# A change to a kernel

A Trainium2 kernel in raw Bass. Each change is traced through the code before it is run; then its result is given, and at the end why.

## The inputs

From the reference program:

~~~python
D_MODEL = 1024
BATCH = 1
SEQ = 1024
DEPTH = 2
CTX_LEN = 256
GRID_W = 64
D_BRANCH = D_MODEL // 2
N_EVEN = (DEPTH + 1) // 2
N_ODD = DEPTH // 2
POOL_WINDOWS = (2, 4, 8, 16)
POOL_GROUP = D_BRANCH // len(POOL_WINDOWS)
SHORT_CONV_W = 3
RWKV_HEAD = 64
RWKV_HEADS = D_BRANCH // RWKV_HEAD
D_DECAY_LORA = 32
D_AAA_LORA = 32
D_GATE_LORA = 96
CONF_CONV_W = 31
EVEN_IN = 6 * D_BRANCH
ODD_IN = 8 * D_BRANCH
NORM_EPS = 1e-6
LNX_EPS = 64e-5
CONF_LN_EPS = 1e-5
_first_inputs = first_inputs
_narrow_inputs = first_inputs
DEPTH_2 = 1
N_ATT_HEADS = 8
ATT_HEAD_DIM = 64
ATT_WIDTH = N_ATT_HEADS * ATT_HEAD_DIM
KV_LATENT = 128
IDX_HEADS = 4
IDX_DIM = 64
TOPK_MAX = 256
Q_BLOCK = 128
N_MLP_GROUPS = 8
MLP_GROUP_DIM = 64
MLP_WIDTH = N_MLP_GROUPS * MLP_GROUP_DIM
CHUNK = 128
MIX_WIDTH = ATT_WIDTH + MLP_WIDTH
D_FF = 2816
DEEPNORM_ALPHA = float((2 * DEPTH_2) ** 0.25)
DEEPNORM_BETA = float((8 * DEPTH_2) ** -0.25)
LN_EPS = 1e-5
_first_inputs_2 = second_inputs
def setup_inputs(seed=0):
    out = dict(first_inputs(seed))
    for name, value in second_inputs(seed + 1).items():
        if name != "x":
            out[name + "_2"] = value
    return out
def setup_inputs(seed=0):
    import zlib
    import numpy as np
    out = dict(_drawn_inputs(seed))
    spreads = {}
    factors = {'kv_norm_g_2': 2.745}
    for name, (base, spread) in spreads.items():
        noise = np.random.default_rng([zlib.crc32(name.encode()), seed]).standard_normal(out[name].shape)
        drawn = base * np.exp(spread * noise) if base else spread * noise
        out[name] = __import__('jax').numpy.asarray(drawn.astype(out[name].dtype))
    for name, factor in factors.items():
        out[name] = (out[name] * factor).astype(out[name].dtype)
    return out
~~~

## The kernel

This version passes the check below. Parts that the changes do not touch are left out, as marked.

~~~python
from contextlib import ExitStack, contextmanager
import itertools
import concourse.bass as bass
import numpy as np
from concourse import mybir
P = 128
D = 1024
KD = D // P
SEQ = 1024
CTX = 256
T = SEQ + CTX
DB = 512
JB = DB // P
LINE = 64
PAD_T = SEQ + 2 + CTX
# ... lines 16 to 27 left out
HALF = 64
# ... lines 29 to 42 left out
        self.base = 0
# ... lines 44 to 63 left out
def program(nc, A):
# ... lines 65 to 69 left out
    dram = lambda name, shape: nc.dram_tensor(name, shape, fp32)
# ... lines 71 to 73 left out
    scan_in = dram("scan_in", [8, JB, P, PAD_T])
# ... lines 75 to 79 left out
    S_R, S_K, S_V, S_KK, S_LD0, S_A0, S_LD1, S_A1 = range(8)
    with root:
        def sb(ctx, name, shape):
            return ctx.enter_context(nc.sbuf_tensor(name, shape, fp32))
        def sem(name):
            return Sem(nc, root, name)
        def two_views(ctx, name, shape, dtypes=(fp32, fp32r)):
            at = -(-nc.sbuf_base // 32) * 32
            first = ctx.enter_context(nc.sbuf_tensor(name, shape, dtypes[0]))
            return first, nc.alloc_sbuf_tensor_at(name + "_again", shape, dtypes[1], offset=at)
        PS = root.enter_context(nc.psum_tensor("PS", [P, 8 * 512], fp32))
        def bank(b, n=512, at=0):
            return PS[:, b * 512 + at:b * 512 + at + n]
# ... lines 93 to 100 left out
        def v(name, j=0, n=1):
            return vec[:, VCOL[name] + j:VCOL[name] + j + n]
        dve_step, act_step, pool_step = sem("dve_step"), sem("act_step"), sem("pool_step")
# ... lines 104 to 108 left out
        stored = [sem(f"stored{s}") for s in range(2)]
        w_high = [sem(f"w_high{s}") for s in range(2)]
        w_low = [sem(f"w_low{s}") for s in range(2)]
        parts_ready = sem("parts_ready")
        high_ready = sem("high_ready")
# ... lines 114 to 123 left out
            def _(pool):
                for q in credited:
                    pool.sem_inc(q.h, 1)
                    q.base += 1
                for e, i in EPS.items():
                    nc.gpsimd.memset(epsc[:, i:i + 1], e).then_inc(pool_step.h, 1)
                nc.gpsimd.memset(avg[:, :], 1.0 / D).then_inc(pool_step.h, 1)
        pool_step.base += 5
        STAT_BANKS = (6, 7, 2)
        squared, summed, totalled = sem("squared"), sem("summed"), sem("totalled")
        class Totals:
# ... lines 135 to 155 left out
            def add(self, dve, gi, n):
                t, w = self.span(gi)
                acc = self.acc[:, t:t + w]
                if self.squares:
                    dve.wait_ge(squared.h, squared.base + gi * KD + n + 1)
                if n == 0:
                    nc.vector.tensor_copy(acc, self.tile(gi, 0)).then_inc(summed.h, 1)
                else:
                    dve.wait_ge(summed.h, summed.base + gi * (KD - 1) + n)
                    nc.vector.tensor_tensor(acc, acc, self.tile(gi, n), ALU.add).then_inc(summed.h, 1)
            def reduce(self, pe, gi):
                n = KD - 1
                t0, _ = self.span(gi)
                pe.wait_ge(summed.h, summed.base + (gi + 1) * n)
# ... lines 170 to 172 left out
                if self.squares:
                    pe.wait_ge(squared.h, squared.base + (gi + 1) * KD)
                for c in self.groups[gi]:
                    t, w = self.chunks[c]
                    nc.tensor.matmul(bank(STAT_BANKS[c], w), avg[:, :], self.tile(gi, n)[:, t - t0:t - t0 + w], start=False,
                                     stop=True).then_inc(totalled.h, 1)
# ... lines 179 to 187 left out
        class Parts:
            def __init__(self, ctx, name, kt, width):
                self.high = ctx.enter_context(nc.sbuf_tensor(f"{name}_high", [P, kt, width], fp32r))
                self.low = ctx.enter_context(nc.sbuf_tensor(f"{name}_low", [P, kt, width], fp32r))
        def high_part(out, x):
            return nc.scalar.activation(out, x, ACT.Copy)
        def low_part(out, x, high):
            return nc.vector.tensor_tensor(out, x, high.bitcast(fp32), ALU.subtract)
        class Weights:
            def __init__(self, ctx, name, kt):
                self.raw, self.raw_rest = two_views(ctx, f"{name}_raw", [P, 2, kt, P])
                self.high = ctx.enter_context(nc.sbuf_tensor(f"{name}_wh", [P, 2, kt, P], fp32r))
# ... lines 200 to 203 left out
            def cut_high(self, act, n, s, kt=None):
                act.wait_ge(w_loaded[s].h, w_loaded[s].base + n * 16 + 16)
                act.wait_ge(tile_done[s].h, tile_done[s].base + n)
                high_part(self.high[:, s, 0:kt], self.raw[:, s, 0:kt]).then_inc(w_high[s].h, 1)
            def cut_low(self, dve, n, s, kt=None):
                dve.wait_ge(w_high[s].h, w_high[s].base + n + 1)
                low_part(self.low[:, s, 0:kt], self.raw[:, s, 0:kt], self.high[:, s, 0:kt]).then_inc(w_low[s].h, 1)
# ... lines 211 to 236 left out
        rstd_ready, scaled, var_summed = sem("rstd_ready"), sem("scaled"), sem("var_summed")
        VAR_BANKS = (2, 5)
        class Cut:
# ... lines 240 to 255 left out
            def on_act(self, act, cs):
                for c in cs:
                    t, w = self.chunks[c]
                    for k in range(self.kt):
                        self.await_rows(act, c, k)
                        high_part(self.parts.high[:, k, t:t + w], self.src[:, k, t:t + w]).then_inc(high_ready.h, 1)
            def on_dve(self, dve, cs):
                for c in cs:
                    t, w = self.chunks[c]
                    for k in range(self.kt):
                        dve.wait_ge(high_ready.h, high_ready.base + self.count(c, k))
                        low_part(self.parts.low[:, k, t:t + w], self.src[:, k, t:t + w],
                                 self.parts.high[:, k, t:t + w]).then_inc(parts_ready.h, 1)
# ... lines 269 to 286 left out
        class Norm(Cut):
# ... lines 288 to 383 left out
            def invert(self, dve, c):
# ... lines 385 to 387 left out
                nc.vector.reciprocal(rstd, rstd).then_inc(rstd_ready.h, 1)
            def scale(self, dve, c, ks):
# ... lines 390 to 393 left out
                for k in ks:
                    nc.vector.scalar_tensor_tensor(self.t(c, k), xT[:, k, t:t + w], self.gain(k, c), self.std[:, c, 0:w],
                                                   ALU.mult, ALU.mult).then_inc(scaled.h, 1)
# ... lines 397 to 404 left out
            def on_act(self, act):
                for c, (t, w) in enumerate(self.chunks):
# ... lines 407 to 409 left out
                    for k in range(KD):
                        act.wait_ge(scaled.h, self.at(scaled) + self.count(c, k))
# ... lines 412 to 416 left out
                        ins.then_inc(high_ready.h, 1)
# ... lines 418 to 420 left out
            def low(self, dve, c, k):
                t, w = self.chunks[c]
                dve.wait_ge(high_ready.h, high_ready.base + self.count(c, k))
# ... lines 424 to 429 left out
                ins.then_inc(parts_ready.h, 1)
# ... lines 431 to 446 left out
            def early_act(self, act, i, total):
# ... lines 448 to 452 left out
                elif i == 9:
                    act.wait_ge(totalled.h, total + 1)
                    self.root(act, 0)
            def early_dve(self, dve, i, total):
                if self.centre and i == 8:
                    dve.wait_ge(totalled.h, total + 1)
# ... lines 459 to 467 left out
            def on_pool(self, pool):
                if not self.in_place or self.bias is None:
                    return
                for c, (t, w) in enumerate(self.chunks):
                    for k in range(KD):
                        pool.wait_ge(parts_ready.h, parts_ready.base + self.count(c, k))
                        x = xT[:, k, t:t + w]
                        nc.gpsimd.tensor_scalar(x, x, self.bias(k, c), None, ALU.add).then_inc(pool_step.h, 1)
            def await_bias(self, dve, k):
                if self.in_place and self.bias is not None:
                    dve.wait_ge(pool_step.h, pool_step.base + self.count(len(self.chunks) - 1, k))
# ... lines 479 to 485 left out
        def combine_stage(name, ring, w_dram, rhs, chunks, groups, update, squares, norm, primed, following, cut=Cut):
            items = [(gi, m) for gi in range(len(groups)) for m in range(KD)]
            n_items = len(items)
            with ExitStack() as ctx:
# ... lines 490 to 493 left out
                with nc.Block(name) as block:
                    @block.sync
                    def _(sp):
                        for i, (gi, m) in enumerate(items):
                            if i >= 2 or not primed:
                                ring.load(sp, i // 2, i % 2, w_dram[m])
                            if i == 1:
                                head.on_sp(sp)
                        load_following(ring, sp, n_items, following)
                    @block.scalar
                    def _(act):
                        def finish(i):
                            gi, m = items[i]
                            if squares:
                                act.wait_ge(evacuated[i % 2].h, evacuated[i % 2].base + i // 2 + 1)
                                totals.square(act, gi, m)
                        steps = in_turn(n_items, lambda i: ring.cut_high(act, i // 2, i % 2), finish, primed, following)
                        head.lead_act(act)
                        next(steps)
                        head.on_act(act, [0])
                        for i, _ in enumerate(steps):
                            if i == 1:
                                head.on_act(act, range(1, len(chunks)))
                            norm.early_act(act, i, totalled.base)
# ... lines 518 to 540 left out
                    def _(pe):
# ... lines 542 to 546 left out
                        for i, (gi, m) in enumerate(items):
# ... lines 548 to 550 left out
                            for c in groups[gi]:
                                t, w = chunks[c]
                                def ready(k):
                                    pe.wait_ge(parts_ready.h, parts_ready.base + head.count(c, k))
# ... lines 555 to 572 left out
        def deepnorm_update(m, t, w, at, alpha=ALPHA):
            x = xT[:, m, t:t + w]
            return nc.vector.scalar_tensor_tensor(x, x, alpha, PS[:, at:at + w], ALU.mult, ALU.add)
        def in_e_stage(ring, parts, head, following):
# ... lines 577 to 601 left out
            with ExitStack() as ctx:
# ... lines 603 to 614 left out
                with nc.Block("in_e") as block:
                    @block.sync
                    def _(sp):
# ... lines 618 to 621 left out
                        for m in range(n_tiles + 3):
# ... lines 623 to 628 left out
                            if m == 3:
                                sp.wait_ge(parts_ready.h, all_cut)
# ... lines 631 to 639 left out
                    def _(pool):
                        nc.gpsimd.memset(pad[:, :], 0.0).then_inc(pool_step.h, 1)
                    @block.tensor
                    def _(pe):
                        def product(m, c):
# ... lines 645 to 650 left out
                            def ready(k):
                                pe.wait_ge(parts_ready.h, parts_ready.base + head.count(c, k))
# ... lines 653 to 680 left out
                    def _(act):
# ... lines 682 to 704 left out
                        act.wait_ge(parts_ready.h, all_cut)
# ... lines 706 to 712 left out
                    def _(dve):
# ... lines 714 to 723 left out
                        def finish(m):
# ... lines 725 to 729 left out
                            if q == U:
                                if i == 0:
                                    dve.wait_ge(pool_step.h, pool_step.base + 1)
# ... lines 733 to 790 left out
                        dve.wait_ge(parts_ready.h, all_cut)
# ... lines 792 to 816 left out
            pool_step.base += 1
# ... lines 818 to 823 left out
        def mix_stage(u_first):
            NH = 2 * JB
            COPIES = 64 + NH
            KK_W = -(-PAD_T // 3)
            KK_CHUNKS = [(c * KK_W, min(KK_W, PAD_T - c * KK_W)) for c in range(3)]
# ... lines 829 to 853 stand in the diff
                    return (zin[:, 1, 0:SEQ], sq[:, 0, 0:SEQ], sq[:, 2, 0:SEQ], u_first[:, 2, 0:SEQ])[j]
                def zv(j):
# ... lines 856 to 861 stand in the diff
                side = (kk_items(0) + two_items("gate", 0) + kk_items(1) + two_items("gate", 1) + kk_items(2)
                        + two_items("gate", 2) + two_items("bonus", 0) + kk_items(3) + two_items("gate", 3)
                        + two_items("bonus", 1) + two_items("bonus", 2) + two_items("bonus", 3))
                side_at = {item: n for n, item in enumerate(side)}
                def side_bank(n, w):
                    return bank(4 + n % 4, w)
                def side_chunk(kind, c):
                    return (KK_CHUNKS if kind == "kk" else MAIN_CHUNKS)[c]
                def row_end(kind, j):
                    return side_at[kind, j, 2 if kind == "kk" else 1] + 1
# ... lines 872 to 880 stand in the diff
                lo_stored = [sem(f"mx_lo_stored{k}").h for k in range(4)]
                LOUT = (S_LD0, S_LD1, S_A0, S_A1)
                with nc.Block("mix") as block:
                    @block.sync
                    def _(sp):
                        def load_row(to, which, j):
                            sp.dma_start(to, scan_in[which, j][:, 0:SEQ]).then_inc(rv_in[j].h, 16)
                        def store_rates(j):
                            for n in range(2):
                                sp.wait_ge(M["pair_ready"], 12 * j + 10 + 2 * n)
                                for d in range(2):
                                    sp.dma_start(scan_in[LOUT[2 * n + d], j], lout[:, (j % 2) * 4 + 2 * n + d, :])\
# ... lines 893 to 899 stand in the diff
                        def store_bonus(j):
                            sp.wait_ge(M["side_used"], row_end("bonus", j))
                            sp.dma_start(bonus_o[j], zv(j)).then_inc(bon_stored[j % 2].h, 16)
                        sp.dma_start(low1[:, :, :], A["low1"]).then_inc(loaded.h, 16)
# ... lines 904 to 914 stand in the diff
                            sp.wait_ge(q.h, q.base)
                        sp.dma_start(gz[:, 0], gate_in[0]).then_inc(gz_in[0][0].h, 16)
# ... lines 917 to 922 left out
                        sp.wait_ge(M["kk_summed"], JB)
# ... lines 924 to 937 left out
                        store_gate(3)
                        store_bonus(1)
# ... lines 940 to 952 stand in the diff
                            act.wait_ge(u_in[j].h, u_in[j].base + 16)
                            for n in range(3):
                                mu = (3 + n) * 4 + j
                                nc.scalar.activation(um[:, n, j, :], u_row(j)[:, 1:PAD_T + 1], ACT.Copy,
                                                     scale=mu_rest[:, mu:mu + 1]).then_inc(M["rested"], 1)
                        def square(j):
                            act.wait_ge(k_in[j].h, 16)
                            if j >= 3:
                                act.wait_ge(M["kk_summed"], j - 2)
                            nc.scalar.activation(sq[:, j % 3, :], zk[:, j, :], ACT.Square, scale=v("k_k", j))\
                                .then_inc(M["kk_squared"], 1)
                        def pair(i):
                            j, n, c = pairs[i]
                            t, w = PAD_CHUNKS[c]
                            act.wait_ge(M["pair_done"], 2 * i + 2)
                            if j >= 2 and c == 0:
                                act.wait_ge(lo_stored[j % 2 * 2 + n], 32 * (j // 2))
                                act.wait_ge(bon_made.h, bon_made.base + j - 1)
                            for d in range(2):
                                nc.scalar.activation(lout[:, (j % 2) * 4 + 2 * n + d, t:t + w], bank(2 * n + d, w), ACT.Sigmoid,
                                                     bias=v(("w0", "a0")[n], d * 4 + j)).then_inc(M["pair_ready"], 1)
                        def bonus_part(j):
# ... lines 975 to 977 left out
                            if j >= 2:
                                act.wait_ge(M["side_done"], row_end("bonus", j - 2))
# ... lines 980 to 984 left out
                        rest(2)
                        square(1)
# ... lines 987 to 996 stand in the diff
                                .then_inc(M["hid_g_ready"], 1)
                        for j in range(JB):
                            for i in range(6 * j, 6 * j + 6):
                                pair(i)
# ... lines 1001 to 1003 left out
                    def _(dve):
# ... lines 1005 to 1007 left out
                        for j in range(JB):
# ... lines 1009 to 1011 left out
                            nc.vector.tensor_tensor(nb[:, j % 2, :], u_row(j)[:, 0:PAD_T], u_row(j)[:, 2:PAD_T + 2], ALU.add)\
                                .then_inc(M["nb_ready"], 1)
                            dve.wait_ge(M["nb_ready"], j + 1)
                            for n in range(3):
                                mu = (3 + n) * 4 + j
                                o = um[:, n, j, :]
# ... lines 1018 to 1029 stand in the diff
                            dve.wait_ge(rv_in[j].h, 32)
                            link(nc.vector.scalar_tensor_tensor(x, lout[:, j % 2 * 4 + 2, 0:SEQ], v("k_a", j), x, ALU.mult,
                                                                ALU.add))
                            link(nc.vector.tensor_tensor(x, x, zk[:, j, 0:SEQ], ALU.mult))
# ... lines 1034 to 1045 stand in the diff
                                    ins = nc.vector.tensor_tensor(x, x, side_bank(n, w), ALU.mult)
                                ins.then_inc(M["side_used"], 1)
                        def gated_rows(j):
# ... lines 1049 to 1053 left out
                        dve.wait_ge(M["low_done"], 4)
                        scaled_rows("kk", 0)
                        gated_rows(0)
                        scaled_rows("kk", 1)
                        bonus(0)
                        gated_rows(1)
                        scaled_rows("kk", 2)
# ... lines 1061 to 1063 left out
                        scaled_rows("kk", 3)
# ... lines 1065 to 1072 left out
                    def _(pe):
                        def low_rank(j):
                            pe.wait_ge(M["mixed"], 3 * j + 3)
                            for c, (t, w) in enumerate(PAD_CHUNKS):
                                for n in range(2):
                                    lo = HALF * n
                                    last = nc.tensor.matmul(PS[lo:lo + HALF, t:t + w], low1[:, j, lo:lo + HALF],
                                                            um[:, n, j, t:t + w], start=j == 0, stop=j == JB - 1,
                                                            skip_group_check=True)
                                    if j == JB - 1 and c == 2:
                                        last.then_inc(M["low_done"], 1)
                            for c, (t, w) in enumerate(MAIN_CHUNKS):
                                last = nc.tensor.matmul(bank(HID_GATE_BANKS[c])[0:96], low1_g[:, j, :],
                                                        um[:, 2, j, t:t + w], start=j == 0, stop=j == JB - 1,
                                                        skip_group_check=True)
                                if j == JB - 1:
                                    last.then_inc(M["low_done"], 1)
                        def squares_summed(j):
                            pe.wait_ge(M["kk_squared"], j + 1)
                            for c, t in enumerate(KK_FROM):
                                at, end = 32 * c, min(32 * c + 32, COPIES)
                                last = nc.tensor.matmul(bank(KK_BANK, KK_W)[at:end], heads_in[:, j, at:end],
                                                        sq[:, j % 3, t:t + KK_W], start=j == 0, stop=j == JB - 1,
                                                        skip_group_check=True)
                            last.then_inc(M["kk_summed"], 1)
                        def pair(i):
                            j, n, c = pairs[i]
# ... lines 1100 to 1109 stand in the diff
                            t, w = side_chunk(kind, c)
                            if n >= 4:
# ... lines 1112 to 1118 stand in the diff
                            else:
                                pe.wait_ge(bon_made.h, bon_made.base + j + 1)
                                ins = nc.tensor.matmul(side_bank(n, w), head_ones[:, :], bon(j)[:, t:t + w], start=True, stop=True)
                            ins.then_inc(M["side_done"], 1)
# ... lines 1123 to 1148 stand in the diff
                q.base += 16
            for q in gz_stored + bon_stored:
                q.base += 16 * (JB // 2)
            for q in (bon_part, bon_made):
                q.base += JB
        def scan_stage():
# ... lines 1155 to 1168 left out
            with ExitStack() as ctx:
# ... lines 1170 to 1199 left out
                scan_stored, scan_in_sem = stored[0], slot_in[0]
# ... lines 1201 to 1208 left out
                def two_banks(b, w=512):
                    return PS[:, b * 512:(b + 2) * 512].rearrange("p (b n) -> p b n", b=2)[:, :, 0:w]
# ... lines 1211 to 1215 left out
                with nc.Block("scan") as block:
                    @block.sync
                    def _(sp):
                        sp.dma_start(reset[:, :, :], A["reset"]).then_inc(reset_in.h, 16)
                        flat_in = scan_in[:].rearrange("a j p t -> p (a j) t")
# ... lines 1221 to 1225 left out
                        def load_turn(fwd, bwd, transposed=None, products=None):
                            for d, (lo, at, t) in enumerate(((4, S_LD0, fwd), (10, S_LD1, bwd))):
                                load_first(lo, at, 1, t, ld_in[d])
                            for n, (lo, count, at, d) in enumerate(PIECES):
                                if transposed and n < 3:
                                    sp.wait_ge(S["transposed"], transposed + 2 * n + 2)
                                elif products is not None:
# ... lines 1233 to 1253 left out
                    def _(dve):
                        link = Link(dve, dve_step)
                        r, k_, vv, kk, ld, aa = range(6)
                        def decays(g, p, ds):
                            if g == 0:
                                dve.wait_ge(reset_in.h, reset_in.base + 16)
                                dve.wait_ge(pool_step.h, pool_step.base + 1)
# ... lines 1261 to 1290 left out
                        def operands(g, p):
                            if g:
                                dve.wait_ge(scan_in_sem.h, g * LOADS + scan_in_sem.base)
                            else:
                                dve.wait_ge(pool_step.h, pool_step.base + 4)
# ... lines 1296 to 1408 left out
                    def _(act):
# ... lines 1410 to 1425 left out
                        def identities():
                            act.wait_ge(loaded.h, loaded.base + 16)
                            act.wait_ge(pool_step.h, pool_step.base + 2)
# ... lines 1429 to 1494 left out
                    def _(pool):
# ... lines 1496 to 1504 left out
                        for n, x in enumerate((plog[:, :, :, :, :, :], LMB[:, :, :, :], LMK[:, :, :, :], ST[:, :, :, :])):
                            nc.gpsimd.memset(x, 0.0).then_inc(pool_step.h, 1)
# ... lines 1507 to 1676 left out
        def rwkv_out_stage(yT, ring, following):
            OF, OB, BON, GZ = range(4)
            NH = 2 * JB
# ... lines 1680 to 1683 left out
            with ExitStack() as ctx:
# ... lines 1685 to 1690 left out
                heads_in = sb(ctx, "ro_heads_in", [P, JB, NH])
                heads_out = sb(ctx, "ro_heads_out", [NH, JB, P])
                heads_in_place = sem("ro_heads")
                with nc.Block("rwkv_out") as block:
                    @block.sync
                    def _(sp):
                        for j in range(JB):
                            for n in (OF, OB):
                                sp.dma_start(tin[:, j, n], scan_out[n][:, j]).then_inc(row_in[j].h, 16)
                            if j == 0:
                                sp.dma_start(head_ones[:, :], A["head_ones"]).then_inc(heads_in_place.h, 16)
                                sp.dma_start(heads_in[:, :, :], A["heads_in"]).then_inc(heads_in_place.h, 16)
                                sp.dma_start(heads_out[:, :, :], A["heads_out"]).then_inc(heads_in_place.h, 16)
                        load_following(ring, sp, 0, following)
                        for j in range(JB):
                            for n, src in ((BON, bonus_o[j]), (GZ, gate_o[j])):
                                sp.dma_start(tin[:, j, n], src).then_inc(side_in[j // 2].h, 16)
                        sp.dma_start(yT[:, JB:2 * JB, :], conf_out[:].rearrange("j p t -> p j t")).then_inc(loaded.h, 16)
                    @block.tensor
                    def _(pe):
# ... lines 1711 to 1718 left out
                        def squares_summed(j):
                            pe.wait_ge(rows_kept.h, rows_kept.base + 2 * j + 2)
                            for c, (t, w) in enumerate(MAIN_CHUNKS):
                                last = nc.tensor.matmul(bank(4 + c)[0:NH], heads_in[:, j, :], sq[:, j % 2, t:t + w],
                                                        start=j == 0, stop=j == JB - 1, skip_group_check=True)
                            last.then_inc(heads_summed.h, 1)
# ... lines 1725 to 1738 left out
                    def _(dve):
# ... lines 1740 to 1749 left out
                        for c, (t, w) in enumerate(MAIN_CHUNKS):
                            dve.wait_ge(std_done.h, std_done.base + c + 1)
                            nc.vector.reciprocal(rstd[:, t:t + w], rstd[:, t:t + w]).then_inc(rstd_ready.h, 1)
# ... lines 1753 to 1764 left out
                    def _(act):
                        for j in range(JB):
                            act.wait_ge(rows_centred.h, rows_centred.base + j + 1)
                            rows = PS[:, j % 2 * 1024:j % 2 * 1024 + SEQ]
                            if j >= 2:
                                act.wait_ge(heads_summed.h, heads_summed.base + j - 1)
                            nc.scalar.activation(sq[:, j % 2], rows, ACT.Square).then_inc(rows_kept.h, 1)
                            nc.scalar.activation(o[:, j], rows, ACT.Copy, scale=v("lnx_g", j)).then_inc(rows_kept.h, 1)
                        for m in range(2):
                            ring.cut_high(act, 0, m)
                        act.wait_ge(heads_summed.h, heads_summed.base + JB)
                        for c, (t, w) in enumerate(MAIN_CHUNKS):
                            nc.scalar.activation(rstd[:, t:t + w], bank(4 + c)[0:NH], ACT.Sqrt, scale=1.0 / 64,
                                                 bias=eps_col(64e-5)[0:NH]).then_inc(std_done.h, 1)
                        act.wait_ge(loaded.h, loaded.base + 16)
# ... lines 1780 to 1828 left out
                    def _(sp):
                        for m in range(2, n_tiles):
                            ring.load(sp, m // 2, m % 2, A["in_o"][tiles[m][0]])
                        for m, (tile, kind, j) in enumerate(tiles):
                            if kind == "plain" and j < U_AHEAD:
                                sp.wait_ge(stored[m % 2].h, stored[m % 2].base + 16 * (stores_ahead(m) + 1))
                                sp.dma_start(u_first[:, j], u_pad[j]).then_inc(landed[j].h, 16)
                    @block.gpsimd
                    def _(pool):
                        nc.gpsimd.memset(zpad[:, :, 0:1], 0.0)
                        nc.gpsimd.memset(zpad[:, :, SEQ + 1:SEQ + 3], 0.0)
                        nc.gpsimd.memset(zpad[:, :, PAD_T + 1:PAD_T + 2], 0.0).then_inc(pool_step.h, 1)
# ... lines 1841 to 2606 left out
        def mixer_stage(mT, ring, head, following):
            NQ, NH = SEQ // P, 8
# ... lines 2609 to 2634 left out
            with ExitStack() as mixer:
# ... lines 2636 to 2729 left out
                        def _(pool):
                            head.on_pool(pool)
# ... lines 2732 to 2970 left out
                def heads_out(j):
# ... lines 2972 to 3016 left out
                    def _(sp):
                        sp.dma_start(causal[:, P:2 * P], A["later"]).then_inc(S["a_loaded"], 16)
                        sp.dma_start(xT[0:NH, 4:6, SEQ:T], A["heads_out"].rearrange("h (k j) t -> h k (j t)", k=2))\
                            .then_inc(S["a_loaded"], 16)
                        sp.wait_ge(S["a_keys"], NH // 2)
                        load_following(ring, sp, 0, following)
# ... lines 3023 to 3105 left out
                    def _(pool):
                        nc.gpsimd.memset(causal[:, 0:P], 0.0)
                        nc.gpsimd.memset(one_row[:, :], 1.0).then_inc(S["a_filled"], 1)
# ... lines 3109 to 3277 left out
                    def _(sp):
                        def load_ada(n):
                            ks = slice(n * pair_k, (n + 1) * pair_k)
                            sp.dma_start(ada[:, ks], A["ada_first"][:, ks]).then_inc(ada_in[n].h, 16)
                        sp.dma_start(vec[:, :], A["vecs"]).then_inc(consts_in.h, 16)
                        sp.dma_start(xT[:, :, SEQ:T], A["ctx"]).then_inc(ctx_in.h, 16)
                        for n in range(PIECES):
                            ks = slice(n * pair_k, (n + 1) * pair_k)
                            sp.dma_start(xT[:, ks, 0:SEQ], A["x"][:, ks]).then_inc(x_in[n].h, 16)
                        load_ada(0)
                        load_ada(1)
                        sp.dma_start(ident[:, :], A["ident"]).then_inc(ident_in.h, 16)
                        for m in range(2):
                            ring.load(sp, 0, m, first_tiles[m])
                        load_ada(2)
                        load_ada(3)
                    @block.scalar
                    def _(act):
                        act.wait_ge(consts_in.h, consts_in.base + 16)
                        nc.scalar.activation(cs[:, :, :], vec[:, VCOL["c"]:VCOL["c"] + 2 * KD].rearrange("p (w k) -> p w k", w=2),
                                             ACT.Silu).then_inc(act_step.h, 1)
                        act.wait_ge(ctx_in.h, ctx_in.base + 16)
                        for n in range(KD):
                            if n % pair_k == 0:
                                act.wait_ge(x_in[n // pair_k].h, x_in[n // pair_k].base + 16)
                            totals.square(act, 0, n)
                        for m in range(2):
                            ring.cut_high(act, 0, m)
                        act.wait_ge(totalled.h, totalled.base + len(ALL_CHUNKS))
                        norm.lead_act(act)
                        act.wait_ge(rows_made.h, rows_made.base + 1)
                        nc.scalar.activation(mod_rows[:, :], bank(ROWS_BANK), ACT.Copy).then_inc(rows_kept.h, 1)
# ... lines 3310 to 3410 left out
    before = (i[:, None] < i[None, :])
# ... lines 3412 to 3416 left out
    for at in (0, 32, 64):
# ... lines 3418 to 3484 left out
    A = {n: nc.dram_tensor("in_" + n, x.shape, fp32, kind="ExternalInput").ap() for n, x in a.items()}
# ... lines 3486 to 3490 left out
~~~

## The check

Each version is built for the chip and then run in the instruction-level simulator with its race detector on. The run must end, and the outputs must be finite and agree with the reference within bounds. A version can fail by a data race, a semaphore race, a deadlock, NaN or inf, wrong values, a read of memory that it has not written, or a refusal by the build. The simulator fills memory that was never written with NaN and refuses most reads of bytes that still belong to an earlier tile.

## Change 1, to the kernel above

~~~diff
--- before.py
+++ after.py
@@ -829,25 +829,26 @@
             KK_FROM = [min(t, PAD_T - KK_W) for t, w in KK_CHUNKS]
             HID_GATE_BANKS, KK_BANK = (3, 7), 6
             with ExitStack() as ctx:
-                um = sb(ctx, "um", [P, 3, JB, PAD_T])
+                um, um_r = two_views(ctx, "um", [P, 3, JB, PAD_T])
                 zin = sb(ctx, "zin", [P, 2, PAD_T + 2])
                 nb = sb(ctx, "nb", [P, 2, PAD_T])
                 zk = sb(ctx, "mx_k", [P, JB, PAD_T])
                 sq = sb(ctx, "kk_sq", [P, 3, PAD_T])
-                nrm = sb(ctx, "kk_norm", [COPIES, KK_W])
-                hid = sb(ctx, "hid", [P, PAD_T])
+                nrm, nrm_rest = two_views(ctx, "kk_norm", [COPIES, KK_W])
+                nrm_high = ctx.enter_context(nc.sbuf_tensor("kk_norm_high", [COPIES, KK_W], fp32r))
                 hid_g = sb(ctx, "hid_g", [96, SEQ])
                 gz = sb(ctx, "gz", [P, JB, SEQ])
                 bonus_at = sb(ctx, "bonus_at", [P, JB])
                 head_ones = sb(ctx, "head_ones", [P, P])
                 low1 = sb(ctx, "low1", [P, JB, P])
                 low1_g = sb(ctx, "low1_g", [P, JB, 96])
-                low2 = sb(ctx, "low2", [P, DB])
                 low2_g = sb(ctx, "low2_g", [96, DB])
                 heads_in = sb(ctx, "heads_in", [P, JB, COPIES])
-                heads_out = sb(ctx, "heads_out", [COPIES, JB, P])
+                heads_out, heads_out_r = two_views(ctx, "heads_out", [COPIES, JB, P])
+                low2_high = ctx.enter_context(nc.sbuf_tensor("low2_high", [P, 4, DB], fp32r))
+                low2_raw, low2_rest = two_views(ctx, "low2", [P, 4, DB])
                 lout = um[:, 0:2].rearrange("p n j t -> p (n j) t")
-                kkr = um[:, 2]
+                hid, kkr = um_r[:, 2, 0:2], um[:, 2, 2:4]
                 def u_row(j):
                     return u_first[:, j] if j < U_AHEAD else zin[:, 0]
                 def zr(j):
@@ -856,6 +857,9 @@
                     return (zin[:, 0, 0:SEQ], sq[:, 1, 0:SEQ], u_first[:, 0, 0:SEQ], u_first[:, 1, 0:SEQ])[j]
                 def bon(j):
                     return nb[:, j % 2, 0:SEQ]
+                tanh = nb[0:HALF, 1, :]
+                low2_in, heads_in_in = summed, totalled
+                low2_cut, hid_cut = high_ready, parts_ready
                 pairs = [(j, n, c) for j in range(JB) for c in range(3) for n in range(2)]
                 kk_items = lambda j: [("kk", j, c) for c in range(3)]
                 two_items = lambda kind, j: [(kind, j, c) for c in range(2)]
@@ -872,9 +876,10 @@
                 k_in = [sem(f"mx_k_in{j}") for j in range(JB)]
                 rv_in = [sem(f"mx_rv_in{j}") for j in range(JB)]
                 names = ("placed", "rested", "nb_ready", "mixed", "low_done", "hid_ready", "hid_g_ready", "kk_squared",
-                         "kk_summed", "kk_root", "kk_inverse", "side_done", "side_used", "kk_stored", "pair_done",
+                         "kk_summed", "kk_root", "kk_inverse", "side_done", "side_used", "pair_done",
                          "pair_ready", "bonus_placed")
                 u_in, gz_stored, bon_stored = landed, slot_free, stored
+                kk_stored = (squared, scaled)
                 gz_in = [(slot_in[0], 16), (slot_in[1], 16), (landed[0], 32), (landed[1], 32)]
                 bon_part, bon_made = std_done, norm_done
                 M = {n: sem("mx_" + n).h for n in names}
@@ -893,7 +898,7 @@
                                         .then_inc(lo_stored[j % 2 * 2 + n], 16)
                         def store_kk(j):
                             sp.wait_ge(M["side_used"], row_end("kk", j))
-                            sp.dma_start(scan_in[S_KK, j], kkr[:, j, :]).then_inc(M["kk_stored"], 16)
+                            sp.dma_start(scan_in[S_KK, j], kkr[:, j % 2, :]).then_inc(kk_stored[j % 2].h, 16)
                         def store_gate(j):
                             sp.wait_ge(M["side_used"], row_end("gate", j))
                             sp.dma_start(gate_o[j], gz[:, j]).then_inc(gz_stored[j % 2].h, 16)
@@ -904,11 +909,15 @@
                         sp.dma_start(low1_g[:, :, :], A["low1_g"]).then_inc(loaded.h, 16)
                         sp.dma_start(zk[:, 0], scan_in[S_K, 0]).then_inc(k_in[0].h, 16)
                         sp.dma_start(zin[:, 0], u_pad[3]).then_inc(u_in[3].h, 16)
-                        sp.dma_start(heads_in[:, :, :], A["heads_in_3"]).then_inc(M["placed"], 16)
+                        sp.dma_start(heads_in[:, :, :], A["heads_in_3"]).then_inc(heads_in_in.h, 16)
                         for j in range(1, JB):
                             sp.dma_start(zk[:, j], scan_in[S_K, j]).then_inc(k_in[j].h, 16)
                         sp.dma_start(heads_out[:, :, :], A["heads_out_3"]).then_inc(M["placed"], 16)
-                        sp.dma_start(low2[:, :], A["low2"]).then_inc(M["placed"], 16)
+                        sp.wait_ge(pool_step.h, pool_step.base + 1)
+                        by_rank = A["low2"].rearrange("(n d r) m -> d r n m", n=2, d=2)
+                        for d in range(2):
+                            for at in (32 * d, HALF + 32 * d):
+                                sp.dma_start(low2_raw[at:at + 32, d::2, :], by_rank[d]).then_inc(low2_in.h, 16)
                         sp.dma_start(low2_g[:, :], A["low2_g"]).then_inc(M["placed"], 16)
                         sp.dma_start(head_ones[:, :], A["head_ones"]).then_inc(M["placed"], 16)
                         for q in stored:
@@ -940,13 +949,19 @@
                         store_rates(3)
                         for j in (2, 3):
                             store_bonus(j)
-                        sp.wait_ge(M["kk_stored"], 16 * JB)
+                        for q in kk_stored:
+                            sp.wait_ge(q.h, q.base + 16 * (JB // 2))
                         for q in lo_stored:
                             sp.wait_ge(q, 32 * JB // 2)
                         for q in gz_stored:
                             sp.wait_ge(q.h, q.base + 16 * (JB // 2))
                         for q in bon_stored:
                             sp.wait_ge(q.h, q.base + 16)
+                    @block.gpsimd
+                    def _(pool):
+                        for q in stored:
+                            pool.wait_ge(q.h, q.base)
+                        nc.gpsimd.memset(low2_raw[:, :, :], 0.0).then_inc(pool_step.h, 1)
                     @block.scalar
                     def _(act):
                         def rest(j):
@@ -987,10 +1002,14 @@
                         rest(3)
                         square(2)
                         square(3)
+                        act.wait_ge(low2_in.h, low2_in.base + 64)
+                        high_part(low2_high[:, :, :], low2_raw[:, :, :]).then_inc(low2_cut.h, 1)
                         act.wait_ge(M["kk_summed"], JB)
                         nc.scalar.activation(nrm[:, :], bank(KK_BANK, KK_W)[0:COPIES], ACT.Sqrt).then_inc(M["kk_root"], 1)
                         act.wait_ge(M["low_done"], 2)
-                        nc.scalar.activation(hid[0:HALF, :], PS[0:HALF, 0:PAD_T], ACT.Tanh).then_inc(M["hid_ready"], 1)
+                        for out in (tanh, hid[0:HALF, 0, :]):
+                            nc.scalar.activation(out, PS[0:HALF, 0:PAD_T], ACT.Tanh).then_inc(M["hid_ready"], 1)
+                        high_part(hid[HALF:P, 1, :], PS[HALF:P, 0:PAD_T]).then_inc(M["hid_ready"], 1)
                         for c, (t, w) in enumerate(MAIN_CHUNKS):
                             act.wait_ge(M["low_done"], 3 + c)
                             nc.scalar.activation(hid_g[:, t:t + w], bank(HID_GATE_BANKS[c])[0:96], ACT.Sigmoid)\
@@ -1018,12 +1037,18 @@
                                 dve.wait_ge(M["rested"], 3 * j + n + 1)
                                 nc.vector.scalar_tensor_tensor(o, nb[:, j % 2, :], mu_half[:, mu:mu + 1], o, ALU.mult,
                                                                ALU.add).then_inc(M["mixed"], 1)
+                        dve.wait_ge(low2_cut.h, low2_cut.base + 1)
+                        low_part(low2_rest[:, :, :], low2_raw[:, :, :], low2_high[:, :, :]).then_inc(hid_cut.h, 1)
                         dve.wait_ge(M["kk_root"], 1)
                         nc.vector.tensor_scalar(nrm[:, :], nrm[:, :], 1e-12, None, ALU.max).then_inc(M["kk_root"], 1)
                         dve.wait_ge(M["kk_root"], 2)
-                        nc.vector.reciprocal(nrm[:, :], nrm[:, :]).then_inc(M["kk_inverse"], 1)
-                        dve.wait_ge(M["low_done"], 2)
-                        nc.vector.tensor_copy(hid[HALF:P, :], PS[HALF:P, 0:PAD_T]).then_inc(M["hid_ready"], 1)
+                        link(nc.vector.reciprocal(nrm[:, :], nrm[:, :]))
+                        link(nc.vector.tensor_copy(nrm_high[:, :], nrm[:, :]))
+                        low_part(nrm_rest[:, :], nrm[:, :], nrm_high[:, :]).then_inc(M["kk_inverse"], 1)
+                        dve.wait_ge(M["hid_ready"], 2)
+                        low_part(hid[HALF:P, 0, :], tanh, hid[0:HALF, 0, :]).then_inc(hid_cut.h, 1)
+                        dve.wait_ge(M["hid_ready"], 3)
+                        low_part(hid[0:HALF, 1, :], PS[HALF:P, 0:PAD_T], hid[HALF:P, 1, :]).then_inc(hid_cut.h, 1)
                         def bonus(j):
                             x = bon(j)
                             dve.wait_ge(bon_part.h, bon_part.base + j + 1)
@@ -1034,12 +1059,15 @@
                             nc.vector.scalar_tensor_tensor(x, x, v("r_k", j), zr(j), ALU.mult, ALU.mult)\
                                 .then_inc(bon_made.h, 1)
                         def scaled_rows(kind, j):
+                            if kind == "kk" and j >= 2:
+                                q = kk_stored[j % 2]
+                                dve.wait_ge(q.h, q.base + 16)
                             for c in range(3 if kind == "kk" else 2):
                                 n = side_at[kind, j, c]
                                 t, w = side_chunk(kind, c)
                                 dve.wait_ge(M["side_done"], n + 1)
                                 if kind == "kk":
-                                    ins = nc.vector.scalar_tensor_tensor(kkr[:, j, t:t + w], zk[:, j, t:t + w], v("k_k", j),
+                                    ins = nc.vector.scalar_tensor_tensor(kkr[:, j % 2, t:t + w], zk[:, j, t:t + w], v("k_k", j),
                                                                          side_bank(n, w), ALU.mult, ALU.mult)
                                 else:
                                     x = (gz[:, j] if kind == "gate" else zv(j))[:, t:t + w]
@@ -1100,10 +1128,10 @@
                             t, w = PAD_CHUNKS[c]
                             if i >= 2:
                                 pe.wait_ge(M["pair_ready"], 2 * i - 2)
-                            for d in range(2):
-                                at = 64 * n + 32 * d
-                                nc.tensor.matmul(bank(2 * n + d, w), low2[at:at + 32, j * P:j * P + P],
-                                                 hid[at:at + 32, t:t + w], start=True, stop=True)\
+                            for q in (2 * n, 2 * n + 1):
+                                x = hid[:, n, t:t + w]
+                                nc.tensor.matmul(bank(q, w), low2_high[:, q, j * P:j * P + P], x, start=True, stop=False)
+                                nc.tensor.matmul(bank(q, w), low2_rest[:, q, j * P:j * P + P], x, start=False, stop=True)\
                                     .then_inc(M["pair_done"], 1)
                         def side_product(kind, j, c):
                             n = side_at[kind, j, c]
@@ -1112,7 +1140,9 @@
                                 pe.wait_ge(M["side_used"], n - 3)
                             if kind == "kk":
                                 at = slice(32 * c, 32 * c + NH)
-                                ins = nc.tensor.matmul(side_bank(n, w), heads_out[at, j, :], nrm[at, KK_W - w:KK_W], start=True, stop=True)
+                                for x in (nrm_high, nrm_rest):
+                                    ins = nc.tensor.matmul(side_bank(n, w), heads_out_r[at, j, :], x[at, KK_W - w:KK_W],
+                                                           start=x is nrm_high, stop=x is nrm_rest)
                             elif kind == "gate":
                                 ins = nc.tensor.matmul(side_bank(n, w), low2_g[:, j * P:j * P + P], hid_g[:, t:t + w],
                                                        start=True, stop=True)
@@ -1123,26 +1153,36 @@
                         pe.wait_ge(loaded.h, loaded.base + 32)
                         low_rank(0)
                         low_rank(1)
-                        pe.wait_ge(M["placed"], 80)
+                        pe.wait_ge(heads_in_in.h, heads_in_in.base + 16)
                         squares_summed(0)
+                        squares_summed(1)
                         low_rank(2)
-                        squares_summed(1)
                         squares_summed(2)
                         squares_summed(3)
                         low_rank(3)
+                        pe.wait_ge(M["placed"], 48)
                         pe.wait_ge(M["kk_inverse"], 1)
                         for c in range(2):
                             side_product("kk", 0, c)
-                        pe.wait_ge(M["hid_ready"], 2)
+                        pe.wait_ge(hid_cut.h, hid_cut.base + 2)
                         pair(0)
                         side_product("kk", 0, 2)
+                        pe.wait_ge(hid_cut.h, hid_cut.base + 3)
+                        pair(1)
                         pe.wait_ge(M["hid_g_ready"], 2)
                         for n, item in enumerate(side[3:]):
-                            i = n + 1
+                            i = n + 2
                             if i < len(pairs):
                                 pair(i)
                             side_product(*item)
             loaded.base += 32
+            pool_step.base += 1
+            low2_in.base += 64
+            for q in kk_stored:
+                q.base += 16 * (JB // 2)
+            heads_in_in.base += 16
+            low2_cut.base += 1
+            hid_cut.base += 3
             for n, q in enumerate(u_in):
                 q.base += 32 if n < 2 else 16
             for q in slot_in:
~~~

### Trace

1. The diff, hunk by hunk.
 - Allocations: `um` gains the view `um_r`. `nrm` gains `nrm_rest` and `nrm_high`. `hid` and `low2` as buffers go. `heads_out_r`, `low2_high`, and `low2_raw`/`low2_rest` arrive. `hid` becomes `um_r[:, 2, 0:2]` and `kkr` becomes `um[:, 2, 2:4]`.
 - Names: `tanh = nb[0:HALF, 1, :]`; `summed`, `totalled`, `high_ready`, `parts_ready`, `squared`, `scaled` are reused as semaphores.
 - SP: kk stores from two slots; `heads_in` on its own semaphore; four low2 loads after a Pool memset; new tail waits.
 - Pool: a memset of `low2_raw`.
 - ACT: the low2 high part, two Tanh outputs, and a Copy of `PS[HALF:P, 0:PAD_T]`.
 - DVE: low2 low part, the nrm split, two hid low parts, kk slot waits.
 - PE: pairs with high and rest weights, kk product in two halves, new order of `squares_summed(1)`, new waits, and `pair(1)` moved ahead.
 - Base updates at the end.

2. Space. `hid` (5128 B) and `low2` (2048 B) leave; `low2_high` and `low2_raw` (8192 B each) and `nrm_high` (428·4 = 1712 B) arrive. Growth is about 10.9 KB per partition. The resident total depends on allocations left out, so it cannot be formed.

3. Do the low2 blocks hold the right rows? `by_rank[d]` has shape [32, 2, 512]; `low2_raw[at:at + 32, d::2, :]` has the same shape, with q = d and d+2. For q = 2n+d, ranks r sit at partitions 32d+r and 64+32d+r, and the rest is zero from the memset. `hid[:, 0]` holds tanh high at 0..63 and its rest at 64..127; `hid[:, 1]` holds high at 64..127 and rest at 0..63. The contraction over 128 partitions gives weight·(high+rest), so the algebra is right.

4. Is the memset ordered with the loads? Pool increments `pool_step` on the memset; SP runs `sp.wait_ge(pool_step.h, pool_step.base + 1)` before the four loads. ACT waits `low2_in.base + 64`, the full 4·16. The Trainium skill's DMA page says only a full count shows landing; 64 is full. `pool_step.base += 1` follows for the scan.

5. Does `placed` still count correctly? It had five loads, 80. Now `heads_out`, `low2_g` and `head_ones` remain: 48, matching `pe.wait_ge(M["placed"], 48)`. `heads_in` is covered by `heads_in_in.base + 16` before `squares_summed(0)`.

6. Can moving `squares_summed(1)` before `low_rank(2)` block? It needs `kk_squared` 2, from `square(1)` on ACT, which waits `k_in[1]` and has no `kk_summed` wait for j < 3. `square(3)` needs `kk_summed` 1, given by `squares_summed(0)`. No cycle appears here.

7. Aliases in `um[:, 2]`. `hid` overwrites the gate mixes of j = 0, 1, read by the gate matmuls of `low_rank(0)` and `low_rank(1)`. ACT writes after `low_done` 2, reached inside `low_rank(3)`; matmuls complete in program order, so those reads are over. `kkr` covers j = 2, 3 and DVE waits `low_done` 4.
 `tanh` lies in `nb[:, 1]`, last read for `mixed` 12, which `low_rank(3)` awaited. That write is ordered too.

8. kk slots. `scaled_rows("kk", 2)` waits `kk_stored[0]` base+16, the store of j = 0; j = 3 waits the store of j = 1. Each semaphore ends at base+32 as SP's tail waits. The SP order of the middle stores is left out.

9. The hid cuts in order on DVE. `hid_cut` takes its increments thus: +1 after `low2_rest`; +2 after `low_part(hid[HALF:P, 0, :], tanh, hid[0:HALF, 0, :])`; +3 after `low_part(hid[0:HALF, 1, :], PS[HALF:P, 0:PAD_T], hid[HALF:P, 1, :])`. The third instruction reads PSUM partitions 64..127, columns 0..1281: banks 0, 1 and part of 2. ACT's Copy of the same region signals `hid_ready` 3, and DVE waits on that between increments 2 and 3.

10. What does PE do at base+2? `pe.wait_ge(hid_cut.h, hid_cut.base + 2)` then `pair(0)`. `pairs[0]` is j=0, n=0, c=0, so q runs over 0 and 1: the matmuls write `bank(0, w)` and `bank(1, w)`, all 128 partitions, with start=True.
 Does anything make PE wait for the third cut or ACT's Copy first? `kk_inverse` comes earlier on DVE than either. `placed` is DMA. The `hid_cut.base + 3` wait stands after `pair(0)` and `side_product("kk", 0, 2)`. Nothing orders them.
 So PE overwrites banks 0 and 1 while DVE may still read, or not yet have read, the second hidden half there. The removed wait `hid_ready` 2 used to cover both evacuations. `pair(0)` needs only `hid[:, 0]` as an operand, but its output lands on the source of `hid[:, 1]`.
 The Trainium skill's PSUM page says a TensorE write against a VectorE or ScalarE access in the same bank and quadrant is a collision, and asks for a guard by bank.

11. Timing. After increment 2 DVE has only the wait for `hid_ready` 3 ahead of a 1282-column PSUM read, about 1.3 µs at one element per cycle. PE is released by the same increment. Overlap on quadrants 2 and 3 is expected, and the missing edge exists on any schedule.

12. `pair(1)` is n=1, c=0, writing banks 2 and 3. `HID_GATE_BANKS` is (3, 7), so bank 3 holds the gate hidden rows, partitions 0..95, which ACT's Sigmoid reads for `hid_g`. PE waits `hid_g_ready` 2 only after `pair(1)`. Formerly `pair(1)` came inside the loop, after that wait. `hid_cut` +3 implies ACT's Copy, which precedes the Sigmoid on ACT, but not the Sigmoid itself. That is a second unordered write against a read.

13. Remaining places. `nrm_rest` subtracts in place over `nrm` after `link` steps, then `kk_inverse`. The kk chunk widths 428, 428, 426 fit one bank. Both DVE inputs of each hid cut start in the same partition quadrant, and only one comes from PSUM.

14. Weighing. The weights, counts and aliases hold as far as printed. Two PSUM hazards stay open: `pair(0)` on banks 0 and 1 against ACT's Copy and the third hid cut, met first, and `pair(1)` on bank 3 against the gate Sigmoid. Wrong values could follow, but the race detector should report the unordered access first. A data race is forecast.

Verdict before the run: it fails with a data race (chance of passing: 4 in 100).

### Result

The version read memory that it had not written, or went out of bounds.

~~~text
RuntimeError: Attempt to read data for sbuf tensor heads_out_again_6860 (id: 68) accessed memory that's potentially conflicting with
  - heads_out (line 88, 
~~~

## Trying a fix

The message, cut after "line 88,", says a read through `heads_out_again` met bytes that belong to `heads_out`. `two_views` names the second view `heads_out_again`. SP's DMA writes only `heads_out`, and nothing writes `heads_out_r`, yet the changed kk product reads `heads_out_r[at, j, :]`. The other printed views are written through the name that PE reads: `low2_rest`, `nrm_rest` and `hid`. A repair must write `heads_out_r` after the load and before PE's kk product reads it. A DVE copy in place does so, as `low_part` does for `low2_rest`; a float32r DMA destination would be a cast, which SP cannot issue. The races of steps 10 and 12 stand behind this stop, so the patch also moves both PE waits ahead of `pair(0)` and `pair(1)`.

~~~diff
--- before.py
+++ after.py
@@ -1040,4 +1040,6 @@
                         dve.wait_ge(low2_cut.h, low2_cut.base + 1)
                         low_part(low2_rest[:, :, :], low2_raw[:, :, :], low2_high[:, :, :]).then_inc(hid_cut.h, 1)
+                        dve.wait_ge(M["placed"], 48)
+                        link(nc.vector.tensor_copy(heads_out_r[:, :, :], heads_out[:, :, :]))
                         dve.wait_ge(M["kk_root"], 1)
                         nc.vector.tensor_scalar(nrm[:, :], nrm[:, :], 1e-12, None, ALU.max).then_inc(M["kk_root"], 1)
@@ -1165,10 +1167,9 @@
                         for c in range(2):
                             side_product("kk", 0, c)
-                        pe.wait_ge(hid_cut.h, hid_cut.base + 2)
+                        pe.wait_ge(hid_cut.h, hid_cut.base + 3)
                         pair(0)
                         side_product("kk", 0, 2)
-                        pe.wait_ge(hid_cut.h, hid_cut.base + 3)
+                        pe.wait_ge(M["hid_g_ready"], 2)
                         pair(1)
-                        pe.wait_ge(M["hid_g_ready"], 2)
                         for n, item in enumerate(side[3:]):
                             i = n + 2
~~~

The copy gives the bytes to `heads_out_r`, and its `link` finishes before `kk_inverse` releases PE. The count 48 is full for the three loads on `placed`, which SP issues before any store, so no cycle arises. PE now meets banks 0 to 3 only after the third cut and both Sigmoids, neither of which needs a pair. No space is added. The left-out store order and the reused semaphores remain the risk. Chance of passing: 77 in 100.

The patched version passed the check.

The run confirms both edits together, and neither was tested alone; the patched version was not run on a chip. The forecast's "must write `heads_out_r`" is too strong: the version before the change reads `heads_out` itself in the kk product and passes. The class of `link` is among the lines left out. The forecast's "banks 0 to 3 only after the third cut and both Sigmoids" is too wide: `pair(0)`, on banks 0 and 1, precedes the Sigmoid wait. `pair(1)` itself needs only the first Sigmoid; the side products after it need both.

## Why change 1 failed

The deciding rule follows from the check's text and the message, which is cut off: bytes last written as one tensor still belong to it, and most reads through another, this one among them, are refused. Before the change the kk product read `heads_out[at, j, :]`, the name that the DMA wrote.

On a chip the bytes are one and the same, and PE's wait for `placed` 48 already meant that the load had landed. The copy only quiets the check.

On a chip. Only the checker objects to this; by the code and the pages no harm to the result on a chip follows (not run).

The trace in hindsight. Step 1 listed `heads_out_r`, but no later step asked who writes it. Step 5 counted the `heads_out` load into `placed` and took arrival of the bytes as enough. Step 13 looked at `nrm_rest` and the chunk widths of the same product and passed over its stationary operand. Searching the printed lines of the failing version for `heads_out_r` finds its creation and one read, with no write.

Step 14's statement that the aliases hold as far as printed was false. Its ranking was wrong too: `side_product("kk", 0, c)` stands before `pair(0)` on PE, so this read is met before either PSUM hazard.

The races of steps 10 and 12 do follow from the printed waits, though the run stopped earlier and did not show them. The patched version has neither. `hid_cut.base + 3` now precedes `pair(0)`, and the third cut that it counts itself waits for ACT's Copy. `hid_g_ready` 2 precedes `pair(1)` and covers the Sigmoid that reads bank 3.

To carry over. To carry over is this: when a change adds a second tensor over the same bytes, see for each read that the last write of those bytes went through the same name; for most reads, a write into the first name does not make the second readable to this checker, even with the right semaphore wait.
